# A change to a kernel

A Trainium2 kernel in raw Bass. Each change is traced through the code before it is run; then its result is given, and at the end why.

## The inputs

From the reference program:

~~~python
D_MODEL = 1024
BATCH = 1
SEQ = 1024
DEPTH = 1
DEC_BATCH = 8
DEC_SEQ = 4
PAST_LEN = 2048
PAGE_SIZE = 128
N_HEADS = 8
QK_NOPE = 64
QK_ROPE = 32
V_HEAD = 64
Q_RANK = 384
KV_RANK = 256
CONV_CH = 512
CONV_WIDTH = 31
D_ATT = N_HEADS * V_HEAD
D_MIX = D_ATT + CONV_CH
D_IN = Q_RANK + KV_RANK + QK_ROPE + 2 * CONV_CH
D_FF = 2816
PLE_DIM = 256
ROPE_BASE = 10000.0
EPS = 1e-6
Q_BLOCK = 128
SCALE = (QK_NOPE + QK_ROPE) ** -0.5
NEG_INF = -1e30
kernel_name = 'hymba_mla_conformer_macaron_ple_step'
~~~

The reference program's inputs, by name, type and shape:

~~~text
x_prompt: float32 [1, 1024, 1024]
x_sample: float32 [8, 4, 1024]
cache_ckv: float32 [1, 160, 128, 256]
cache_kpe: float32 [1, 160, 128, 32]
state_conv: float32 [1, 8, 30, 512]
page_table: int32 [8, 16]
p_prompt: float32 [1, 1, 1024, 256]
p_sample: float32 [1, 8, 4, 256]
g_ff1: float32 [1, 1024]
w1_gate: float32 [1, 1024, 2816]
w1_up: float32 [1, 1024, 2816]
w1_down: float32 [1, 2816, 1024]
g_mix: float32 [1, 1024]
w_in: float32 [1, 1024, 1696]
g_q: float32 [1, 384]
w_q_up: float32 [1, 384, 8, 96]
g_kv: float32 [1, 256]
w_uk: float32 [1, 256, 8, 64]
w_uv: float32 [1, 256, 8, 64]
conv_w: float32 [1, 31, 512]
conv_b: float32 [1, 512]
g_cn: float32 [1, 512]
b_cn: float32 [1, 512]
w_o: float32 [1, 1024, 1024]
g_ff2: float32 [1, 1024]
w2_gate: float32 [1, 1024, 2816]
w2_up: float32 [1, 1024, 2816]
w2_down: float32 [1, 2816, 1024]
g_ple: float32 [1, 1024]
w_pg: float32 [1, 1024, 1024]
b_pg: float32 [1, 1024]
w_pp: float32 [1, 256, 1024]
g_final: float32 [1024]
~~~

## The kernel

This version passes the check below. Parts that the changes do not touch are left out, as marked.

~~~python
from contextlib import ExitStack
import concourse.bass as bass
from concourse import mybir
P = 128
D_MODEL, SEQ, DEC_B, DEC_T = 1024, 1024, 8, 4
ROWS = SEQ + DEC_B * DEC_T
NRB = 3
RB = ROWS // NRB
KC = D_MODEL // P
D_FF = 2816
GROUPS = D_FF // (2 * P)
Q_RANK, KV_RANK, ROPE, NOPE, VH = 384, 256, 32, 64, 64
QC, VC = Q_RANK // P, KV_RANK // P
HEADS = 8
PAIRS = HEADS // 2
CONV_CH, TAPS = 512, 31
CC = CONV_CH // P
HIST = TAPS - 1
PAGE, N_PAGES = 128, 16
PAST = PAGE * N_PAGES
TH = HEADS * DEC_T
NEW = DEC_B * DEC_T
QB = SEQ // P
SCALE = (NOPE + ROPE) ** -0.5
EPS = 1e-6
RAW = 2
RING = 6
FFN_SLOTS = GROUPS * 6
WIN_TILES = 14
N_FF1 = 0
N_WIN = N_FF1 + FFN_SLOTS
N_WO = N_WIN + WIN_TILES
N_FF2 = N_WO + KC
N_PLE = N_FF2 + FFN_SLOTS
PLE_ORDER = ["pp0", "g0", "p0", "p1", "p2", "g1", "g2", "g3", "pp1", "g4", "g5", "g6", "g7"]
PLE_RING = {"pp0": 4, "g0": 5, "g1": 0, "g2": 1, "g3": 2, "pp1": 3, "g4": 5, "g5": 0, "g6": 1, "g7": 2}
N_ALL = N_PLE + len(PLE_ORDER)
FF2_RING = N_FF2 % RING
G_FF1, G_MIX, G_FF2, G_PLE, G_FIN = (KC * i for i in range(5))
G_Q = 5 * KC
G_KV = G_Q + QC
G_CN = G_KV + VC
B_CN = G_CN + CC
B_CONV = B_CN + CC
B_PG = B_CONV + CC
W_CONV = B_PG + KC
N_GAINS = W_CONV + CC * TAPS
PW_PE = 0
PW_NOPE = PW_PE + QC * 2 * ROPE
PW_UK = PW_NOPE + QC * P
PW_UV = PW_UK + VC * P
PW_UKT = PW_UV + VC * P
PW = PW_UKT + 2 * KV_RANK
DOWN = NRB * KC
T_FF1 = 0
T_WIN = T_FF1 + 6 * GROUPS
T_FF2 = T_WIN + CC * NRB
T_PLE = T_FF2 + 6 * GROUPS
Y_NORM1 = 0
Y_FF1 = Y_NORM1 + NRB
Y_WIN = Y_FF1 + DOWN * GROUPS + 2
WIN_SINGLES = ([(0, 0), (1, 0), (2, 0), "sum", (3, 0)] + [(j, r) for r in (1, 2) for j in range(4)]
               + [(j, r) for j in (4, 5) for r in range(NRB)])
Y_LAT = Y_WIN + len(WIN_SINGLES)
Y_LN = Y_LAT + 2 * NRB
Y_WO = Y_LN + 2 * NRB
WO_ORDER = ([(o, r) for o in (0, 1) for r in range(NRB)] + [(o, 0) for o in range(2, 8)]
# ... lines 68 to 70 left out
Y_PLE = Y_FF2 + DOWN * GROUPS + NRB
PLE_TILES = [(4 * half + i, r) for half in range(2) for r in range(NRB) for i in range(4)]
C96 = 3
K96 = (KV_RANK + ROPE) // C96
TOK = 256
TILES = PAST // TOK
LAST = 2 * TILES - 1
PPT = TOK // PAGE
LAT = KV_RANK + ROPE
BUFS = 4
LOOP_TAPS = QB
Z_PROJ = 12
class Tally:
    def __init__(self, eng, sem):
        self.eng, self.sem, self.n, self.off = eng, sem, 0, 0
    def hit(self, ins):
        ins.then_inc(self.sem, 1)
        self.n += 1
    def sync(self):
        self.eng.wait_ge(self.sem, self.off + self.n)
def program(nc, wstream, pairw, xT, hist, gains, trig, ident_d, tri_d, smask_d, cache,
            wuv_d, ptab_d, yT, ckvT, kpeT, convp, convs):
    f32, f32r, i32 = mybir.dt.float32, mybir.dt.float32r, mybir.dt.int32
    ALU, ACT, AX = mybir.AluOpType, mybir.ActivationFunctionType, mybir.AxisListType
    ctx = ExitStack()
    def scope():
        return ExitStack()
    def sb(st, name, shape, dt=f32):
        return st.enter_context(nc.sbuf_tensor(name, shape, dt))
    ident = sb(ctx, "ident", [P, P])
    ones = sb(ctx, "ones", [P, P])
    gain = sb(ctx, "gain", [P, N_GAINS])
# ... lines 103 to 120 left out
    SS = sb(zs, "SS", [P, 2, TOK + NEW])
# ... lines 122 to 129 left out
    sqs = sb(zb, "sqs", [P, QC, RB])
    vext = sb(zb, "vext", [P, CC, HIST + SEQ])
    vs = sb(zb, "vs", [P, CC, DEC_B, HIST + DEC_T])
# ... lines 133 to 157 left out
    V = sb(zc, "V", [P, QB, P])
# ... lines 159 to 174 left out
    PT = sb(zo, "PT", [P, 2, 2, SEQ])
    sb(zo, "pad_o2", [P, CC * ROWS - 4 * SEQ + CC * ROWS])
    cacc = sb(zo, "cacc", [P, CC, ROWS])
    zo.close()
    zb.close()
    ps = ctx.enter_context(nc.psum_tensor("ps", [P, 8, 512], f32))
    psf = ps[:, :, :].rearrange("p b n -> p (b n)")
    def sem(name):
        return ctx.enter_context(nc.semaphore(name))
    x_in = [sem(f"x_in{r}") for r in range(NRB)]
    const_in = sem("const_in")
    hist_in = sem("hist_in")
    raw_in = [sem(f"raw_in{i}") for i in range(RAW)]
    ready0 = sem("ready0")
# ... lines 189 to 197 left out
    n32_ready, n_high, n_ready = sem("n32_ready"), sem("n_high"), sem("n_ready")
# ... lines 199 to 210 left out
        sem(n) for n in ("ln_red", "ln_cent", "ln_sq", "ln_root", "ln_scaled", "ln_act", "ln_hi", "ln_lo"))
    c_in = [sem(f"c_in{i}") for i in range(BUFS)]
    c_used = sem("c_used")
    wuv_in = sem("wuv_in")
    lt_ready, lt_done = sem("lt_ready"), sem("lt_done")
    ss_ready, ss_max, ss_exp = sem("ss_ready"), sem("ss_max"), sem("ss_exp")
    pt_ready, pt_done = sem("pt_ready"), sem("pt_done")
    acc_done, olat_ready = sem("acc_done"), sem("olat_ready")
    ot_ready, ot_done = sem("ot_ready"), sem("ot_done")
    out_state = sem("out_state")
    dve_step, act_step = sem("dve_step"), sem("act_step")
    def rows(r):
        return slice(r * RB, (r + 1) * RB)
    def kap(i):
        return i if i < 4 else 4 + 2 * (i - 4)
    def load_tile(eng, n, seqs):
        if n >= BUFS:
            eng.wait_ge(c_used, n - BUFS + 1)
        grp, c = divmod(n, TILES)
        for j in seqs:
            for pg in range(PPT):
                at = (4 * grp + j) * N_PAGES + PPT * c + pg
                page = eng.value_load(ptab[0:1, at:at + 1], min_val=0, max_val=cache.shape[0] - 1)
                eng.dma_start(ctile[n % BUFS][:, j, pg, :], cache[page]).then_inc(c_in[n % BUFS], 16)
    block = ctx.enter_context(nc.Block())
    @block.sync
    def _(sp):
        for r in range(NRB):
            sp.dma_start(h[:, :, rows(r)], xT[:, :, rows(r)]).then_inc(x_in[r], 16)
            if r == 0:
                for s in range(RAW):
                    sp.dma_start(raw[s][:, :], wstream[s]).then_inc(raw_in[s], 16)
                sp.dma_start(gain[:, :], gains).then_inc(const_in, 16)
        sp.dma_start(ident[:, :], ident_d).then_inc(const_in, 16)
        sp.dma_start(tri[:, :], tri_d).then_inc(const_in, 16)
        sp.dma_start(smask[:, :, :], smask_d).then_inc(const_in, 16)
        sp.dma_start(ptab[:, :], ptab_d).then_inc(const_in, 16)
        with sp.Fori(0, (N_WO - RAW) // RAW) as g:
            for s in range(RAW):
# ... lines 250 to 254 left out
        with sp.Fori(1, PAIRS) as p:
            sp.wait_ge(proj_ready, Z_PROJ * p)
            sp.dma_start(pw[:, :], pairw[p]).then_inc(pw_in, 16)
        sp.wait_ge(const_in, 5 * 16)
        sp.wait_ge(proj_ready, Z_PROJ * PAIRS)
        load_tile(sp, 0, (0, 1, 2, 3))
        sp.wait_ge(rope_done, PAIRS)
        load_tile(sp, 1, (0, 1, 2, 3))
        sp.dma_start(wuv[:, :, :], wuv_d).then_inc(wuv_in, 16)
        sp.wait_ge(av_ready, PAIRS * QB)
        for n in range(2, LAST + 1):
            load_tile(sp, n, (0, 1, 2))
        sp.wait_ge(c_used, LAST + 1)
        for s in range(RAW):
            sp.dma_start(raw[(N_WO + s) % RAW][:, :], wstream[N_WO + s]).then_inc(raw_in[(N_WO + s) % RAW], 16)
# ... lines 270 to 278 left out
    def _(pool):
        nc.gpsimd.memset(ones[:, :], 1.0).then_inc(ready0, 1)
        nc.gpsimd.memset(stat[:, 23:24], EPS).then_inc(ready0, 1)
        nc.gpsimd.memset(stat[:, 16:17], 0.0).then_inc(pair_free, 2)
        nc.gpsimd.memset(stat[:, 17:18], 0.0).then_inc(one_free, 4)
        nc.gpsimd.memset(stat[:, 18:19], 0.0).then_inc(proj_free, 4)
        nc.gpsimd.memset(stat[:, 19:20], 0.0).then_inc(s_free, 2)
        nc.gpsimd.memset(stat[:, 20:21], 0.0).then_inc(t4_done, 1)
        nc.gpsimd.memset(stat[:, 21:22], 0.0).then_inc(t5_done, 1)
        nc.gpsimd.memset(stat[:, 22:23], 0.0).then_inc(av_lo, 2)
        pool.wait_ge(n_ready, 2 * NRB)
        nc.gpsimd.memset(vext[:, :, 0:HIST], 0.0).then_inc(ready0, 1)
        for c in range(CC):
            pool.dma_start(vs[:, c, :, 0:HIST], hist[:, c]).then_inc(hist_in, 16)
        pool.wait_ge(lat_norm, 2 * NRB)
        pool.dma_start(ckvT, ckv[:, :, :]).then_inc(out_state, 16)
        pool.wait_ge(kpe_ready, 1)
        pool.dma_start(kpeT, kpe[:, :]).then_inc(out_state, 16)
        pool.wait_ge(hist_in, 16 * CC)
        pool.wait_ge(pair_free, 2 + T_FF2)
        pool.dma_start(convp, vext[:, :, SEQ:SEQ + HIST]).then_inc(out_state, 16)
        for c in range(CC):
            pool.dma_start(convs[:, c], vs[:, c, :, DEC_T:DEC_T + HIST]).then_inc(out_state, 16)
        for r in range(NRB):
            pool.wait_ge(n32_ready, 4 * NRB + r + 1)
            pool.dma_start(yT[:, :, rows(r)], n32[:, :, :]).then_inc(y_out, 16)
        pool.wait_ge(y_out, 16 * NRB)
        pool.wait_ge(out_state, 16 * (3 + CC))
    @block.tensor
    def _(pe):
        def split_product(out, w_h, w_l, x_h, x_l, first, last):
            nc.tensor.matmul(out, w_l, x_h, start=first, stop=False)
            nc.tensor.matmul(out, w_h, x_l, start=False, stop=False)
            return nc.tensor.matmul(out, w_h, x_h, start=False, stop=last)
        def contract(out, ring, r, chunks=KC, src=(n_hi, n_lo), cols=0):
            for c in range(chunks):
                w = slice(cols + c * P, cols + (c + 1) * P)
                last = split_product(out, whi[ring][:, w], wlo[ring][:, w], src[0][:, c, rows(r)],
                                     src[1][:, c, rows(r)], c == 0, c == chunks - 1)
            return last
        def row_sum(y, wait_sem, wait_val, src):
            pe.wait_ge(wait_sem, wait_val)
            pe.wait_ge(one_free, y + 1)
            nc.tensor.matmul(ps[:, 4 + y % 4, 0:RB], ones[:, :], src, start=True, stop=True).then_inc(one_ready, 1)
        def norm_sum(norm, r, y):
            row_sum(y, sq_summed, NRB * norm + r + 1, red[:, :])
        def ffn(n0, t0, y0, norm, ring0):
            t0h = t0 - (CC * NRB if t0 else 0)
            def body(g, first, last):
                def hidden(t):
                    r, f = divmod(t, 2)
                    pe.wait_ge(w_split, 6 * g + (n0 + 2 * f + 1))
                    pe.wait_ge(n_ready, NRB * norm + r + 1)
                    pe.wait_ge(pair_free, 6 * g + (t0 + t + 1))
                    b = 2 * ((t0 + t) % 2)
                    contract(ps[:, b, 0:RB], (ring0 + 2 * f) % RING, r)
                    pe.wait_ge(w_split, 6 * g + (n0 + 2 * f + 2))
                    contract(ps[:, b + 1, 0:RB], (ring0 + 2 * f + 1) % RING, r).then_inc(pair_ready, 1)
                def down_part(o, r, f, y):
                    s = (ring0 + 4 + f) % RING
                    w = slice(o * P, (o + 1) * P)
                    return split_product(ps[:, 4 + y % 4, 0:RB], whi[s][:, w], wlo[s][:, w],
                                         hid_hi[:, f, rows(r)], hid_lo[:, f, rows(r)], f == 0, f == 1)
# ... lines 342 to 378 left out
            body(GROUPS - 1, False, True)
        pe.wait_ge(ready0, 2)
        norm_sum(0, 0, Y_NORM1)
        norm_sum(0, 1, Y_NORM1 + 1)
# ... lines 383 to 394 left out
        for c in range(CC):
            for r in range(NRB):
# ... lines 397 to 403 left out
                if 0 <= x < 2 * NRB:
                    row_sum(y, lat_red, x + 1, sqs[:, 0, :])
                    y += 1
        pe.wait_ge(const_in, 5 * 16)
        with pe.Fori(0, PAIRS) as p:
            pe.wait_ge(pw_in, 16 * p + 16)
            def proj(z, m, n, kc, col, width, rhs, col0=0):
                out = ps[0:m, 4 + z % 4, col0:col0 + n]
                for c in range(kc):
                    last = nc.tensor.matmul(out, pw[:, col + c * width:col + (c + 1) * width], rhs(c),
                                            start=(c == 0), stop=(c == kc - 1))
                return last
            for z in range(3):
                if z == 2:
                    pe.wait_ge(av_lo, QB * p + 2)
                pe.wait_ge(proj_free, Z_PROJ * p + (z + 1))
                proj(z, 2 * ROPE, RB, QC, PW_PE, 2 * ROPE, lambda c: cq[:, c, rows(z)]).then_inc(proj_ready, 1)
# ... lines 421 to 447 left out
            def scores(i):
                for hh in range(2):
                    pe.wait_ge(s_free, 2 * QB * p + (2 * i + hh + 1))
                    w = (i + 1) * P
                    for c in range(0, w, 512):
                        e = min(w, c + 512)
                        last = nc.tensor.matmul(psf[:, hh * 1024 + c:hh * 1024 + e], q[:, hh, i * P:(i + 1) * P],
                                                k[:, hh, c:e], start=True, stop=True)
                    last.then_inc(s_ready, 1)
            def transposes(i):
                for hh in range(2):
                    pe.wait_ge(p_norm, 2 * QB * p + (2 * i + hh + 1))
                    for c in range(0, i + 1, 4):
                        if i < 4:
# ... lines 462 to 464 left out
                        ready, done = ((t4_ready, t4_done), (t5_ready, t5_done))[bank - 4]
                        pe.wait_ge(done, 12 * p + (idx + 1))
                        for j in range(c, min(i + 1, c + 4)):
                            last = nc.tensor.transpose(ps[:, bank, (j - c) * P:(j - c + 1) * P],
                                                       pr[:, i % 2, hh, j * P:(j + 1) * P], ident[:, :])
                        last.then_inc(ready, 1)
            def values(i):
                pe.wait_ge(t4_done, 12 * p + (1 + kap(i + 1)))
                pe.wait_ge(t5_done, 12 * p + (1 + kap(i + 1)))
                pe.wait_ge(av_lo, QB * p + (i + 1))
                for j in range(i + 1):
                    for hh in range(2):
                        last = nc.tensor.matmul(ps[VH * hh:VH * (hh + 1), 6 + i % 2, 0:P],
                                                V[:, j, VH * hh:VH * (hh + 1)], PT[:, i % 2, hh, j * P:(j + 1) * P],
                                                start=(j == 0), stop=(j == i))
                last.then_inc(av_ready, 1)
# ... lines 481 to 488 left out
        def latents_T(n, j):
            x = 4 * n + j
            if x >= 2:
                pe.wait_ge(lt_done, x - 1)
            for pg in range(PPT):
                for c in range(C96):
                    last = nc.tensor.transpose(ps[0:K96, 2 * (x % 2) + pg, c * P:(c + 1) * P],
                                               ctile[n % BUFS][:, j, pg, c * K96:(c + 1) * K96], ident[:, :])
            last.then_inc(lt_ready, 1)
# ... lines 498 to 516 left out
        def sample_probs_T(n):
            pe.wait_ge(ss_exp, n + 1)
            if n:
                pe.wait_ge(pt_done, n)
            for pg in range(PPT):
                last = nc.tensor.transpose(ps[:, 6, pg * P:(pg + 1) * P], SS[:, n % 2, pg * P:(pg + 1) * P],
                                           ident[:, :])
            if n % TILES == TILES - 1:
                last = nc.tensor.transpose(ps[0:NEW, 6, TOK:TOK + P], SS[:, n % 2, TOK:TOK + NEW], ident[:, :])
            last.then_inc(pt_ready, 1)
# ... lines 527 to 544 left out
        def outputs_T(grp):
            pe.wait_ge(olat_ready, grp + 1)
            pe.wait_ge(ot_done, grp + 1)
            for c in range(VC):
                last = nc.tensor.transpose(ps[:, 7, KV_RANK + c * P:KV_RANK + (c + 1) * P], olat[:, c * P:(c + 1) * P],
                                           ident[:, :])
            last.then_inc(ot_ready, 1)
# ... lines 552 to 618 left out
    def _(act):
        step = Tally(act, act_step)
        def high(n, ring, idx=None, add=0):
            act.wait_ge(raw_in[n % RAW], 16 * (n // RAW + 1) + 8 * add)
            nc.scalar.activation(whi[ring][:, :], raw[n % RAW][:, :], ACT.Copy).then_inc(w_hi, 1)
        def squares(norm, r, sem_, val, src=h, dst=sq, ready=sq_ready, summed=sq_summed):
            act.wait_ge(sem_, val)
            kk = NRB * norm + r
            if kk:
                act.wait_ge(summed, kk)
            nc.scalar.activation(dst[:, :, :], src[:, :, rows(r)], ACT.Square).then_inc(ready, 1)
        def norm_high(norm, r):
            act.wait_ge(n32_ready, NRB * norm + r + 1)
            nc.scalar.activation(n_hi[:, :, rows(r)], n32[:, :, :], ACT.Copy).then_inc(n_high, 1)
        def norm_root(norm, r, y, then_high=True):
            act.wait_ge(one_ready, y + 1)
            if norm == 4 and r:
                act.wait_ge(n32_ready, NRB * norm + r)
            nc.scalar.activation(rstd[:, :], ps[:, 4 + y % 4, 0:RB], ACT.Sqrt, scale=1.0 / D_MODEL,
                                 bias=stat[:, 23:24]).then_inc(root, 1)
            if norm < 4 and then_high:
                norm_high(norm, r)
        def ffn(n0, t0, y0, norm, ring0, nexts):
            def body(g, first, last):
                def hidden(t):
                    r, f = divmod(t, 2)
                    act.wait_ge(pair_ready, 6 * g + (t0 + t + 1))
                    act.wait_ge(pair_free, 6 * g + (t0 + t + 1))
                    nc.scalar.activation(gact[:, t % 2, :], ps[:, 2 * ((t0 + t) % 2), 0:RB], ACT.Silu)\
                        .then_inc(act_gate, 1)
                    act.wait_ge(pair_free, 6 * g + (t0 + t + 3))
                    nc.scalar.activation(hid_hi[:, f, rows(r)], prod[:, t % 2, :], ACT.Copy).then_inc(hid_high, 1)
                def next_high(i):
                    if not last:
                        high(n0 + 6 + i, (ring0 + i) % RING, add=6 * g)
                    elif i < len(nexts):
                        high(*nexts[i])
# ... lines 656 to 685 left out
            body(GROUPS - 1, False, True)
        act.wait_ge(ready0, 2)
        high(N_FF1, 0)
        high(N_FF1 + 1, 1)
# ... lines 690 to 700 left out
        def lat_squares(m, r):
            n_src, c = ((cq, QC), (ckv, VC))[m]
            act.wait_ge(one_free, 4 + Y_WIN + WIN_SINGLES.index((4, 2)) + 1)
            if NRB * m + r:
                act.wait_ge(lat_norm, NRB * m + r)
            nc.scalar.activation(sqs[:, 0:c, :], n_src[:, :, rows(r)], ACT.Square).then_inc(lat_sq, 1)
        def gate(c, r):
            t = T_WIN + c * NRB + r
            act.wait_ge(pair_ready, t + 1)
            b = 2 * (t % 2) + 1
            if r < NRB - 1:
                nc.scalar.activation(vext[:, c, HIST + r * RB:HIST + (r + 1) * RB], ps[:, b, 0:RB], ACT.Sigmoid)\
                    .then_inc(act_gate, 1)
            else:
                nc.scalar.activation(vext[:, c, HIST + r * RB:HIST + SEQ], ps[:, b, 0:SEQ - r * RB], ACT.Sigmoid)
                nc.scalar.activation(vs[:, c, :, HIST:HIST + DEC_T],
                                     ps[:, b, SEQ - r * RB:RB].rearrange("p (b t) -> p b t", b=DEC_B), ACT.Sigmoid)\
                    .then_inc(act_gate, 1)
        def lat_root_(x):
            m, r = divmod(x, NRB)
            y = Y_LAT + x
            act.wait_ge(one_ready, y + 1)
            nc.scalar.activation(sqs[:, 1, :], ps[:, 4 + y % 4, 0:RB], ACT.Sqrt, scale=1.0 / (P * (QC, VC)[m]),
                                 bias=stat[:, 23:24]).then_inc(lat_root, 1)
# ... lines 725 to 738 left out
        with act.Fori(0, PAIRS) as p:
            def evac(z, dsts):
                act.wait_ge(proj_ready, Z_PROJ * p + (z + 1))
                for d, s in dsts:
                    last = nc.scalar.activation(d, s, ACT.Copy)
                last.then_inc(proj_free, 1)
# ... lines 745 to 759 left out
            def untile(i):
                for x in range(1 if i < 4 else 2):
                    act.wait_ge(t4_ready, 12 * p + (kap(i) + x + 1))
                    n = min(i + 1, 4) * P
                    nc.scalar.activation(PT[:, i % 2, x, 0:n], ps[:, 4, 0:n], ACT.Copy).then_inc(t4_done, 1)
            def high_av(i):
                act.wait_ge(av_ready, QB * p + (i + 1))
                nc.scalar.activation(n_hi[:, p, i * P:(i + 1) * P], ps[:, 6 + i % 2, 0:P], ACT.Copy).then_inc(av_hi, 1)
            for i in range(QB):
                if i:
                    untile(i - 1)
                for hh in range(2):
                    u = 2 * i + hh
                    act.wait_ge(s_max, 2 * QB * p + (u + 1))
                    w = (i + 1) * P
                    nc.scalar.activation(pr[:, i % 2, hh, 0:w], psf[:, 1024 * hh:1024 * hh + w], ACT.Exp,
# ... lines 776 to 780 left out
            high_av(QB - 1)
        act.wait_ge(const_in, 5 * 16)
        def latents_out(n, j):
            if n >= 2:
                act.wait_ge(ss_ready, n - 1)
            x = 4 * n + j
            act.wait_ge(lt_ready, x + 1)
            b = 2 * (x % 2)
            nc.scalar.activation(ttile[n % 2][:, j, :, :].rearrange("p c (g t) -> p g c t", g=PPT),
                                 ps[0:K96, b:b + 2, 0:C96 * P].rearrange("p g (c t) -> p g c t", c=C96), ACT.Copy)\
                .then_inc(lt_done, 1)
        def probs_out(n):
            act.wait_ge(pt_ready, n + 1)
            if n >= 2:
                act.wait_ge(c_used, n - 1)
            if n % TILES == TILES - 1:
                nc.scalar.activation(PT2[0:NEW, n % 2, PPT, :], ps[0:NEW, 6, TOK:TOK + P], ACT.Copy)
            nc.scalar.activation(PT2[:, n % 2, 0:PPT, :], ps[:, 6, 0:TOK].rearrange("p (g t) -> p g t", g=PPT), ACT.Copy)\
                .then_inc(pt_done, 1)
        def sample_exp(n):
            act.wait_ge(ss_max, n + 1)
            if n >= 2:
                act.wait_ge(pt_ready, n - 1)
                act.wait_ge(acc_done, n - 1)
            m, e, neg = n % 2, (n - 1) % 2, stat[:, 2 + n % 2:3 + n % 2]
            if n % TILES:
                nc.scalar.activation(stat[:, 4 + m:5 + m], stat[:, e:e + 1], ACT.Exp, bias=neg, scale=SCALE)
            w = TOK + (NEW if n % TILES == TILES - 1 else 0)
            nc.scalar.activation(SS[:, m, 0:w], ps[:, 4 + m, 0:w], ACT.Exp, bias=neg, scale=SCALE,
                                 accum_out=stat[:, 6 + m:7 + m]).then_inc(ss_exp, 1)
        act.wait_ge(av_ready, PAIRS * QB)
        load_tile(act, 2, (3,))
        load_tile(act, 3, (3,))
        for n in range(LAST + 3):
            for j in range(4):
                if n <= LAST:
                    latents_out(n, j)
                if j == 1 and n >= 2:
                    probs_out(n - 2)
            if 1 <= n <= LAST + 1:
                sample_exp(n - 1)
            if BUFS <= n + 2 <= LAST:
                load_tile(act, n + 2, (3,))
        act.wait_ge(av_ready, PAIRS * QB + 1)
        nc.scalar.activation(n_hi[:, 0:PAIRS, SEQ:ROWS], ps[:, 6, 0:PAIRS * NEW].rearrange("p (a n) -> p a n", a=PAIRS),
                             ACT.Copy).then_inc(av_hi, 1)
        for r in range(NRB):
            act.wait_ge(ln_cent, r + 1)
            nc.scalar.activation(lnsq[:, :, :], cacc[:, :, rows(r)], ACT.Square).then_inc(ln_sq, 1)
            y = Y_LN + 2 * r + 1
            act.wait_ge(one_ready, y + 1)
            nc.scalar.activation(sqs[:, 2, :], ps[:, 4 + y % 4, 0:RB], ACT.Sqrt, scale=1.0 / CONV_CH,
# ... lines 833 to 838 left out
            act.wait_ge(ln_act, CC * (r + 1))
            nc.scalar.activation(n_hi[:, CC:KC, rows(r)], cacc[:, :, rows(r)], ACT.Copy).then_inc(ln_hi, 1)
        for o in range(KC):
            if o >= RING:
                act.wait_ge(one_ready, Y_WO + NRB * (o - RING + 1))
            high(N_WO + o, (N_WO + o) % RING)
        def wo_y(tile):
            return Y_WO + WO_ORDER.index(tile)
# ... lines 847 to 865 left out
        for i, (o, r) in enumerate(PLE_TILES):
# ... lines 867 to 869 left out
            nc.scalar.activation(gact[:, t % 2, :], ps[:, 2 * (t % 2), 0:RB], ACT.Sigmoid,
                                 bias=gain[:, B_PG + o:B_PG + o + 1]).then_inc(act_gate, 1)
            if i == 2:
                norm_root(3, 2, Y_PLE - 1)
# ... lines 874 to 883 left out
    def _(ve):
        step = Tally(ve, dve_step)
        def low(n, ring, add=0):
            ve.wait_ge(w_hi, n + 1 + add)
            nc.vector.tensor_tensor(wlo[ring][:, :], raw[n % RAW][:, :], whi[ring][:, :].bitcast(f32), ALU.subtract)\
                .then_inc(w_split, 1)
        def norm_sum(norm, r, y):
            ve.wait_ge(sq_ready, NRB * norm + r + 1)
            if y is not None:
                ve.wait_ge(one_ready, y + 1)
            nc.vector.tensor_reduce(red[:, :], sq[:, :, :].rearrange("p c n -> p n c"), AX.X, ALU.add)\
                .then_inc(sq_summed, 1)
        def norm_recip(norm, r):
            ve.wait_ge(root, NRB * norm + r + 1)
            nc.vector.reciprocal(rstd[:, :], rstd[:, :]).then_inc(one_free, 1)
# ... lines 899 to 913 left out
        def add_tile(o, r, y, factor, base=0):
            ve.wait_ge(one_ready, base + (y + 1))
            nc.vector.scalar_tensor_tensor(out=h[:, o, rows(r)], in0=ps[:, 4 + y % 4, 0:RB], scalar=factor,
                                           in1=h[:, o, rows(r)], op0=ALU.mult, op1=ALU.add).then_inc(one_free, 1)
        def ffn(n0, t0, y0, norm, ring0, nexts, g_this, g_next):
            t0h = t0 - (CC * NRB if t0 else 0)
            def body(g, first, last):
                def hidden(t):
                    r, f = divmod(t, 2)
                    ve.wait_ge(act_gate, 6 * g + (t0 + t + 1))
                    nc.vector.tensor_tensor(prod[:, t % 2, :], gact[:, t % 2, :],
                                            ps[:, 2 * ((t0 + t) % 2) + 1, 0:RB], ALU.mult).then_inc(pair_free, 1)
                    ve.wait_ge(hid_high, 6 * g + (t0h + t + 1))
                    nc.vector.tensor_tensor(hid_lo[:, f, rows(r)], prod[:, t % 2, :],
                                            hid_hi[:, f, rows(r)].bitcast(f32), ALU.subtract).then_inc(hid_ready, 1)
                def next_low(i):
                    if not last:
                        low(n0 + 6 + i, (ring0 + i) % RING, 6 * g)
                    elif i < len(nexts):
                        low(*nexts[i])
                def adds(r, lo, hi):
                    for o in range(lo, hi):
                        add_tile(o, r, y0 + KC * r + (r if last else 0) + o, 0.5, DOWN * g)
# ... lines 937 to 973 left out
        norm_sum(0, 0, None)
        ve.wait_ge(const_in, 5 * 16)
        norm_sum(0, 1, Y_NORM1)
        norm_apply(0, 0, Y_NORM1, G_FF1)
# ... lines 978 to 984 left out
        def take(j, r):
            yy = Y_WIN + WIN_SINGLES.index((j, r))
            ve.wait_ge(one_ready, yy + 1)
            dst = (cq[:, j, rows(r)] if j < QC else ckv[:, j - QC, rows(r)] if j < QC + VC else kpe[:, rows(r)])
            src = ps[:, 4 + yy % 4, 0:RB] if j < QC + VC else ps[0:ROPE, 4 + yy % 4, 0:RB]
            nc.vector.tensor_copy(dst, src).then_inc(one_free, 1)
        def lat_sum(m, r):
            ve.wait_ge(lat_sq, NRB * m + r + 1)
            for x in range(1, (QC, VC)[m]):
                last = nc.vector.tensor_tensor(sqs[:, 0, :], sqs[:, 0, :], sqs[:, x, :], ALU.add)
                if x < (QC, VC)[m] - 1:
                    step.hit(last)
                    step.sync()
            last.then_inc(lat_red, 1)
        def lat_apply(m, r):
            src, c, g0 = ((cq, QC, G_Q), (ckv, VC, G_KV))[m]
            yy = Y_LAT + NRB * m + r
            ve.wait_ge(lat_root, NRB * m + r + 1)
            nc.vector.reciprocal(sqs[:, 1, :], sqs[:, 1, :]).then_inc(one_free, 1)
            ve.wait_ge(one_free, 4 + yy + 1)
            for x in range(c):
                last = nc.vector.scalar_tensor_tensor(out=src[:, x, rows(r)], in0=src[:, x, rows(r)],
                                                      scalar=gain[:, g0 + x:g0 + x + 1], in1=sqs[:, 1, :],
                                                      op0=ALU.mult, op1=ALU.mult)
            last.then_inc(lat_norm, 1)
        def glu(c, r):
# ... lines 1011 to 1013 left out
            if r < NRB - 1:
                v = vext[:, c, HIST + r * RB:HIST + (r + 1) * RB]
                nc.vector.tensor_tensor(v, v, ps[:, b, 0:RB], ALU.mult).then_inc(pair_free, 1)
            else:
                v = vext[:, c, HIST + r * RB:HIST + SEQ]
                nc.vector.tensor_tensor(v, v, ps[:, b, 0:SEQ - r * RB], ALU.mult)
                v = vs[:, c, :, HIST:HIST + DEC_T]
                nc.vector.tensor_tensor(v, v, ps[:, b, SEQ - r * RB:RB].rearrange("p (b t) -> p b t", b=DEC_B),
                                        ALU.mult).then_inc(pair_free, 1)
        for tile in WIN_SINGLES:
            if tile == "sum":
# ... lines 1025 to 1052 left out
        S0, S1 = ckv[:, 0, SEQ:ROWS], ckv[:, 1, SEQ:ROWS]
        for dst, src in ((newT[:, 0, :], S0[0:K96]), (newT[0:32, 1, :], S0[K96:P]), (newT[32:64, 1, :], S1[0:32]),
                         (newT[64:K96, 1, :], S1[32:64]), (newT[0:64, 2, :], S1[64:P]),
                         (newT[64:K96, 2, :], kpe[:, SEQ:ROWS])):
            nc.vector.tensor_copy(dst, src)
        nc.vector.tensor_copy(k[NOPE:NOPE + ROPE, 0, :], kpe[:, 0:SEQ])
        nc.vector.tensor_copy(k[NOPE:NOPE + ROPE, 1, :], kpe[:, 0:SEQ]).then_inc(kpe_ready, 1)
        ve.wait_ge(ready0, 3)
        ve.wait_ge(hist_in, 16 * CC)
        per_pair = 3 + 2 + 2 * LOOP_TAPS + 16 * 3
        done_before = step.n
        with ve.Fori(0, PAIRS) as p:
            step.off = per_pair * p
            ve.wait_ge(proj_free, Z_PROJ * p + (4 + 3))
            nc.vector.memset(stat[:, 22:23], 0.0)
            step.hit(nc.vector.stream_shuffle(qsw[:, :], qraw[:, :], swap))
            step.sync()
            step.hit(nc.vector.tensor_tensor(qraw[:, :], qraw[:, :], cs[:, 0, :], ALU.mult))
            step.hit(nc.vector.tensor_tensor(qsw[:, :], qsw[:, :], cs[:, 1, :], ALU.mult))
            step.sync()
            nc.vector.tensor_tensor(q[NOPE:NOPE + ROPE, 0, :], qraw[0:ROPE, :], qsw[0:ROPE, :], ALU.add)
            nc.vector.tensor_tensor(q[NOPE:NOPE + ROPE, 1, :], qraw[ROPE:2 * ROPE, :], qsw[ROPE:2 * ROPE, :],
                                    ALU.add).then_inc(rope_done, 1)
            ve.wait_ge(rope_done, p + 1)
            for hh in range(2):
                step.hit(nc.vector.tensor_copy(qabs[NOPE:K96, 2, :, bass.ds(8 * p + 4 * hh, 4)],
                                               q[NOPE:NOPE + ROPE, hh, SEQ:ROWS].rearrange("p (b t) -> p b t", b=DEC_B)))
            def tap(x):
                w = gain[:, bass.ds(p * TAPS + (W_CONV + x), 1)]
                out_s = cacc[:, p, SEQ:ROWS].rearrange("p (b t) -> p b t", b=DEC_B)
                if x == 0:
                    b = gain[:, bass.ds(p + B_CONV, 1)]
                    step.hit(nc.vector.tensor_scalar(cacc[:, p, 0:SEQ], vext[:, p, 0:SEQ], w, b, ALU.mult, ALU.add))
                    step.hit(nc.vector.tensor_scalar(out_s, vs[:, p, :, 0:DEC_T], w, b, ALU.mult, ALU.add))
                else:
                    step.sync()
                    step.hit(nc.vector.scalar_tensor_tensor(out=cacc[:, p, 0:SEQ], in0=vext[:, p, x:x + SEQ],
                                                            scalar=w, in1=cacc[:, p, 0:SEQ], op0=ALU.mult, op1=ALU.add))
                    step.hit(nc.vector.scalar_tensor_tensor(out=out_s, in0=vs[:, p, :, x:x + DEC_T], scalar=w,
                                                            in1=out_s, op0=ALU.mult, op1=ALU.add))
            def untile(i):
                for x in range(1 if i < 4 else 2):
                    ve.wait_ge(t5_ready, 12 * p + (kap(i) + x + 1))
                    if i < 4:
                        nc.vector.tensor_copy(PT[:, i % 2, 1, 0:(i + 1) * P], ps[:, 5, 0:(i + 1) * P])\
                            .then_inc(t5_done, 1)
                    else:
                        nc.vector.tensor_copy(PT[:, i % 2, x, 512:(i + 1) * P], ps[:, 5, 0:(i - 3) * P])\
                            .then_inc(t5_done, 1)
            def low_av(i):
                ve.wait_ge(av_hi, QB * p + (i + 1))
                nc.vector.tensor_tensor(n_lo[:, p, i * P:(i + 1) * P], ps[:, 6 + i % 2, 0:P],
                                        n_hi[:, p, i * P:(i + 1) * P].bitcast(f32), ALU.subtract).then_inc(av_lo, 1)
            for i in range(QB):
                for hh in range(2):
                    u = 2 * i + hh
                    ve.wait_ge(s_ready, 2 * QB * p + (u + 1))
                    diag = psf[:, 1024 * hh + i * P:1024 * hh + (i + 1) * P]
                    step.hit(nc.vector.tensor_tensor(diag, diag, tri[:, :], ALU.add))
                    step.sync()
                    step.hit(nc.vector.reduce_max(stat[:, u % 4:u % 4 + 1], psf[:, 1024 * hh:1024 * hh + (i + 1) * P], AX.X))
                    step.sync()
                    nc.vector.tensor_scalar(stat[:, 4 + u % 4:5 + u % 4], stat[:, u % 4:u % 4 + 1], -SCALE, None,
                                            ALU.mult).then_inc(s_max, 1)
                if i:
                    untile(i - 1)
                tap(i)
                for hh in range(2):
                    u = 2 * i + hh
                    ve.wait_ge(s_free, 2 * QB * p + (2 + u + 1))
                    step.hit(nc.vector.reciprocal(stat[:, 12 + u % 4:13 + u % 4], stat[:, 8 + u % 4:9 + u % 4]))
                    step.sync()
                    w = (i + 1) * P
                    nc.vector.tensor_scalar(pr[:, i % 2, hh, 0:w], pr[:, i % 2, hh, 0:w],
                                            stat[:, 12 + u % 4:13 + u % 4], None, ALU.mult).then_inc(p_norm, 1)
                if i:
                    low_av(i - 1)
            untile(QB - 1)
            low_av(QB - 1)
            assert step.n - done_before == per_pair, (step.n - done_before, per_pair)
        step.off = 0
        step.n = done_before + per_pair * PAIRS
        step.sync()
        taps = [(c, x) for x in range(LOOP_TAPS, TAPS) for c in range(CC)]
        written = [0] * CC
        def convolve(n):
            for c, x in taps[:n]:
                w = gain[:, W_CONV + c * TAPS + x:W_CONV + c * TAPS + x + 1]
                if written[c]:
                    ve.wait_ge(dve_step, written[c])
                step.hit(nc.vector.scalar_tensor_tensor(out=cacc[:, c, 0:SEQ], in0=vext[:, c, x:x + SEQ], scalar=w,
                                                        in1=cacc[:, c, 0:SEQ], op0=ALU.mult, op1=ALU.add))
                out_s = cacc[:, c, SEQ:ROWS].rearrange("p (b t) -> p b t", b=DEC_B)
                step.hit(nc.vector.scalar_tensor_tensor(out=out_s, in0=vs[:, c, :, x:x + DEC_T], scalar=w,
                                                        in1=out_s, op0=ALU.mult, op1=ALU.add))
                written[c] = step.n
            del taps[:n]
        def sample_max(n):
            m, e = n % 2, (n - 1) % 2
            ve.wait_ge(ss_ready, n + 1)
            bank = ps[:, 4 + m, :]
            w = TOK
            if n % TILES == TILES - 1:
                w += NEW
                step.hit(nc.vector.tensor_tensor(bank[:, TOK:w], bank[:, TOK:w], smask[:, n // TILES, :], ALU.add))
                step.sync()
            if n >= 1:
                ve.wait_ge(ss_exp, n)
            if n % TILES:
                step.hit(nc.vector.reduce_max(stat[:, 10:11], bank[:, 0:w], AX.X))
                step.sync()
                step.hit(nc.vector.tensor_tensor(stat[:, m:m + 1], stat[:, 10:11], stat[:, e:e + 1], ALU.max))
            else:
                step.hit(nc.vector.reduce_max(stat[:, m:m + 1], bank[:, 0:w], AX.X))
            step.sync()
            nc.vector.tensor_scalar(stat[:, 2 + m:3 + m], stat[:, m:m + 1], -SCALE, None, ALU.mult).then_inc(ss_max, 1)
        def accumulate(n):
            m, e = n % 2, (n - 1) % 2
            ve.wait_ge(c_used, n + 1)
            alpha, total, before = (stat[:, x:x + 1] for x in (4 + m, 8 + m, 8 + e))
            if n % TILES:
                step.hit(nc.vector.scalar_tensor_tensor(out=total, in0=before, scalar=alpha,
                                                        in1=stat[:, 6 + m:7 + m], op0=ALU.mult, op1=ALU.add))
                nc.vector.scalar_tensor_tensor(out=olat[:, :], in0=olat[:, :], scalar=alpha, in1=ps[:, 7, 0:KV_RANK],
                                               op0=ALU.mult, op1=ALU.add).then_inc(acc_done, 1)
            else:
                step.hit(nc.vector.tensor_copy(total, stat[:, 6 + m:7 + m]))
                nc.vector.tensor_copy(olat[:, :], ps[:, 7, 0:KV_RANK]).then_inc(acc_done, 1)
            ve.wait_ge(acc_done, n + 1)
            if n % TILES == TILES - 1:
                step.sync()
                step.hit(nc.vector.reciprocal(stat[:, 12:13], total))
                step.sync()
                nc.vector.tensor_scalar(olat[:, :], olat[:, :], stat[:, 12:13], None, ALU.mult).then_inc(olat_ready, 1)
        def take_outputs(grp):
            ve.wait_ge(ot_ready, grp + 2)
            nc.vector.tensor_copy(olatT[:, :, grp, :], ps[:, 7, KV_RANK:2 * KV_RANK].rearrange("p (c n) -> p c n", c=VC))\
                .then_inc(ot_done, 1)
        ve.wait_ge(ot_ready, 1)
        nc.vector.tensor_copy(ckvnew[:, :], ps[0:NEW, 7, KV_RANK:2 * KV_RANK]).then_inc(ot_done, 1)
        for n in range(LAST + 3):
            convolve(3)
            if 1 <= n <= LAST + 1:
                sample_max(n - 1)
            convolve(3)
            if n == TILES + 2:
                take_outputs(0)
            if n >= 2:
                accumulate(n - 2)
        take_outputs(1)
        assert not taps
        ve.wait_ge(av_hi, PAIRS * QB + 1)
        nc.vector.tensor_tensor(n_lo[:, 0:PAIRS, SEQ:ROWS], ps[:, 6, 0:PAIRS * NEW].rearrange("p (a n) -> p a n", a=PAIRS),
                                n_hi[:, 0:PAIRS, SEQ:ROWS].bitcast(f32), ALU.subtract).then_inc(av_lo, 1)
        step.sync()
        for r in range(NRB):
            c = cacc[:, :, rows(r)]
            for m in range(2):
                y = Y_LN + 2 * r + m
                if m == 0:
                    src = c
                    if r:
                        ve.wait_ge(ln_lo, r)
                else:
                    ve.wait_ge(ln_sq, r + 1)
                    src = lnsq[:, :, :]
                nc.vector.tensor_reduce(sqs[:, 0, :], src.rearrange("p c n -> p n c"), AX.X, ALU.add).then_inc(ln_red, 1)
                ve.wait_ge(one_ready, y + 1)
                if m == 0:
# ... lines 1222 to 1226 left out
                else:
                    ve.wait_ge(ln_root, r + 1)
                    nc.vector.reciprocal(sqs[:, 2, :], sqs[:, 2, :]).then_inc(one_free, 1)
                    ve.wait_ge(one_free, 4 + y + 1)
                    nc.vector.tensor_tensor(c, c, sqs[:, 2:3, :].broadcast_to([P, CC, RB]), ALU.mult)\
# ... lines 1232 to 1237 left out
        def wo_y(tile):
            return Y_WO + WO_ORDER.index(tile)
# ... lines 1240 to 1287 left out
def kernel(x_prompt, x_sample, cache_ckv, cache_kpe, state_conv, page_table, p_prompt, p_sample,
# ... lines 1289 to 1295 left out
    def A(x):
        return np.asarray(x)
    def by_chunk(v):
        return A(v).reshape(-1, P).T
    def cols(w):
        w = A(w)
        kk, nn = w.shape[0] // P, w.shape[1] // P
        return w.reshape(kk, P, nn, P).transpose(2, 1, 0, 3).reshape(nn, P, kk * P)
    def ffn_slots(wg, wu, wd):
        g, u, d = cols(wg[0]), cols(wu[0]), A(wd[0]).reshape(-1, P, D_MODEL)
        s = np.stack([g[0::2], u[0::2], g[1::2], u[1::2], d[0::2], d[1::2]], axis=1)
        return s.reshape(-1, P, 1024)
# ... lines 1308 to 1339 left out
    pos = np.concatenate([np.arange(SEQ), np.tile(PAST + np.arange(DEC_T), DEC_B)]).astype(f)
    ang = (pos[:, None] * inv[None, :]).astype(f).T
    cos, sin = np.cos(ang), np.sin(ang)
    trig = np.stack([np.tile(np.concatenate([cos, cos]), (2, 1)), np.tile(np.concatenate([-sin, sin]), (2, 1))], axis=1)
# ... lines 1344 to 1359 left out
    for name, a in ins.items():
        a = np.ascontiguousarray(a)
        arrays[f"in_{name}"] = a
        args.append(nc.dram_tensor(f"in_{name}", a.shape, mybir.dt.from_np(a.dtype), kind="ExternalInput").ap())
    for name, shape in outs.items():
        args.append(nc.dram_tensor(f"out_{name}", shape, mybir.dt.float32, kind="ExternalOutput").ap())
    program(nc, *args)
    r = run_bass_kernel_spmd(nc, [arrays], core_ids=[0]).results[0]
    def rowsT(a):
        return a.transpose(2, 1, 0).reshape(ROWS, -1)
# ... lines 1370 to 1376 left out
~~~

## The check

Each version is built for the chip and then run in the instruction-level simulator with its race detector on. The run must end, and the outputs must be finite and agree with the reference within bounds. A version can fail by a data race, a semaphore race, a deadlock, NaN or inf, wrong values, a read of memory that it has not written, or a refusal by the build. The simulator fills memory that was never written with NaN and refuses most reads of bytes that still belong to an earlier tile. The race detector takes semaphore waits and drains, with what follows from them, as order. Queue order serves between TensorE's matmuls and transposes, except in the row-tile case below; on another engine it does not order a compute instruction's write after an earlier compute instruction's read, whatever the distance. It also counts as data races, when nothing orders them, two engines on one PSUM bank and 32-partition quadrant, reads included; two matmuls from different row tiles of one tiling mode into one bank and quadrant; and two Pool instructions in which different Q7 cores both read or both write the same 16 partitions, the cores being counted from each operand's start partition. A wait on an engine's compute instruction covers its earlier compute instructions. Most reads of SBUF or PSUM bytes last written under another tensor's name are refused, padding included.

## Change 1, to the kernel above

~~~diff
--- before.py
+++ after.py
@@ -78,7 +78,7 @@
 PPT = TOK // PAGE
 LAT = KV_RANK + ROPE
 BUFS = 4
-LOOP_TAPS = QB
+POOL_FIRST = 8
 Z_PROJ = 12
 class Tally:
     def __init__(self, eng, sem):
@@ -219,16 +219,24 @@
     ot_ready, ot_done = sem("ot_ready"), sem("ot_done")
     out_state = sem("out_state")
     dve_step, act_step = sem("dve_step"), sem("act_step")
+    pool_tap = sem("pool_tap")
     def rows(r):
         return slice(r * RB, (r + 1) * RB)
     def kap(i):
         return i if i < 4 else 4 + 2 * (i - 4)
-    def load_tile(eng, n, seqs):
+    def tap_operands(c, x):
+        def by_seq(a):
+            return a.rearrange("p (b t) -> p b t", b=DEC_B)
+        flat = sqs[:, :, :].rearrange("p c n -> p (c n)")
+        return (((cacc[:, c, 0:SEQ], vext[:, c, x:x + SEQ], flat[:, 0:SEQ]),
+                 (by_seq(cacc[:, c, SEQ:ROWS]), vs[:, c, :, x:x + DEC_T], by_seq(flat[:, SEQ:ROWS]))),
+                gain[:, W_CONV + c * TAPS + x:W_CONV + c * TAPS + x + 1], gain[:, B_CONV + c:B_CONV + c + 1])
+    def load_tile(eng, n, seqs, pages=range(PPT)):
         if n >= BUFS:
             eng.wait_ge(c_used, n - BUFS + 1)
         grp, c = divmod(n, TILES)
         for j in seqs:
-            for pg in range(PPT):
+            for pg in pages:
                 at = (4 * grp + j) * N_PAGES + PPT * c + pg
                 page = eng.value_load(ptab[0:1, at:at + 1], min_val=0, max_val=cache.shape[0] - 1)
                 eng.dma_start(ctile[n % BUFS][:, j, pg, :], cache[page]).then_inc(c_in[n % BUFS], 16)
@@ -299,6 +307,24 @@
         pool.dma_start(convp, vext[:, :, SEQ:SEQ + HIST]).then_inc(out_state, 16)
         for c in range(CC):
             pool.dma_start(convs[:, c], vs[:, c, :, DEC_T:DEC_T + HIST]).then_inc(out_state, 16)
+        done = 0
+        for c, x in [(1, x) for x in range(POOL_FIRST)] + [(c, x) for x in range(TAPS) for c in (2, 3)]:
+            both, w, b = tap_operands(c, x)
+            if x == 0:
+                for acc, src, _ in both:
+                    last = nc.gpsimd.tensor_scalar(acc, src, w, b, ALU.mult, ALU.add)
+                last.then_inc(pool_tap, 1)
+                done += 1
+                continue
+            pool.wait_ge(pool_tap, done)
+            for _, src, product in both:
+                last = nc.gpsimd.tensor_scalar(product, src, w, None, ALU.mult)
+            last.then_inc(pool_tap, 1)
+            pool.wait_ge(pool_tap, done + 1)
+            for acc, _, product in both:
+                last = nc.gpsimd.tensor_tensor(acc, acc, product, ALU.add)
+            last.then_inc(pool_tap, 1)
+            done += 2
         for r in range(NRB):
             pool.wait_ge(n32_ready, 4 * NRB + r + 1)
             pool.dma_start(yT[:, :, rows(r)], n32[:, :, :]).then_inc(y_out, 16)
@@ -817,10 +843,10 @@
                     latents_out(n, j)
                 if j == 1 and n >= 2:
                     probs_out(n - 2)
+                if j % 2 and BUFS <= n + 1 <= LAST:
+                    load_tile(act, n + 1, (3,), (j // 2,))
             if 1 <= n <= LAST + 1:
                 sample_exp(n - 1)
-            if BUFS <= n + 2 <= LAST:
-                load_tile(act, n + 2, (3,))
         act.wait_ge(av_ready, PAIRS * QB + 1)
         nc.scalar.activation(n_hi[:, 0:PAIRS, SEQ:ROWS], ps[:, 6, 0:PAIRS * NEW].rearrange("p (a n) -> p a n", a=PAIRS),
                              ACT.Copy).then_inc(av_hi, 1)
@@ -1059,7 +1085,7 @@
         nc.vector.tensor_copy(k[NOPE:NOPE + ROPE, 1, :], kpe[:, 0:SEQ]).then_inc(kpe_ready, 1)
         ve.wait_ge(ready0, 3)
         ve.wait_ge(hist_in, 16 * CC)
-        per_pair = 3 + 2 + 2 * LOOP_TAPS + 16 * 3
+        per_pair = 3 + 2 + 16 * 3
         done_before = step.n
         with ve.Fori(0, PAIRS) as p:
             step.off = per_pair * p
@@ -1077,19 +1103,6 @@
             for hh in range(2):
                 step.hit(nc.vector.tensor_copy(qabs[NOPE:K96, 2, :, bass.ds(8 * p + 4 * hh, 4)],
                                                q[NOPE:NOPE + ROPE, hh, SEQ:ROWS].rearrange("p (b t) -> p b t", b=DEC_B)))
-            def tap(x):
-                w = gain[:, bass.ds(p * TAPS + (W_CONV + x), 1)]
-                out_s = cacc[:, p, SEQ:ROWS].rearrange("p (b t) -> p b t", b=DEC_B)
-                if x == 0:
-                    b = gain[:, bass.ds(p + B_CONV, 1)]
-                    step.hit(nc.vector.tensor_scalar(cacc[:, p, 0:SEQ], vext[:, p, 0:SEQ], w, b, ALU.mult, ALU.add))
-                    step.hit(nc.vector.tensor_scalar(out_s, vs[:, p, :, 0:DEC_T], w, b, ALU.mult, ALU.add))
-                else:
-                    step.sync()
-                    step.hit(nc.vector.scalar_tensor_tensor(out=cacc[:, p, 0:SEQ], in0=vext[:, p, x:x + SEQ],
-                                                            scalar=w, in1=cacc[:, p, 0:SEQ], op0=ALU.mult, op1=ALU.add))
-                    step.hit(nc.vector.scalar_tensor_tensor(out=out_s, in0=vs[:, p, :, x:x + DEC_T], scalar=w,
-                                                            in1=out_s, op0=ALU.mult, op1=ALU.add))
             def untile(i):
                 for x in range(1 if i < 4 else 2):
                     ve.wait_ge(t5_ready, 12 * p + (kap(i) + x + 1))
@@ -1116,7 +1129,6 @@
                                             ALU.mult).then_inc(s_max, 1)
                 if i:
                     untile(i - 1)
-                tap(i)
                 for hh in range(2):
                     u = 2 * i + hh
                     ve.wait_ge(s_free, 2 * QB * p + (2 + u + 1))
@@ -1133,18 +1145,23 @@
         step.off = 0
         step.n = done_before + per_pair * PAIRS
         step.sync()
-        taps = [(c, x) for x in range(LOOP_TAPS, TAPS) for c in range(CC)]
+        taps = ([(0, x) for x in range(POOL_FIRST)]
+                + [(c, x) for x in range(POOL_FIRST, TAPS) for c in (0, 1)])
         written = [0] * CC
         def convolve(n):
             for c, x in taps[:n]:
-                w = gain[:, W_CONV + c * TAPS + x:W_CONV + c * TAPS + x + 1]
                 if written[c]:
                     ve.wait_ge(dve_step, written[c])
-                step.hit(nc.vector.scalar_tensor_tensor(out=cacc[:, c, 0:SEQ], in0=vext[:, c, x:x + SEQ], scalar=w,
-                                                        in1=cacc[:, c, 0:SEQ], op0=ALU.mult, op1=ALU.add))
-                out_s = cacc[:, c, SEQ:ROWS].rearrange("p (b t) -> p b t", b=DEC_B)
-                step.hit(nc.vector.scalar_tensor_tensor(out=out_s, in0=vs[:, c, :, x:x + DEC_T], scalar=w,
-                                                        in1=out_s, op0=ALU.mult, op1=ALU.add))
+                elif c == 1:
+                    ve.wait_ge(pool_tap, 2 * POOL_FIRST - 1)
+                both, w, b = tap_operands(c, x)
+                for acc, src, _ in both:
+                    if x:
+                        last = nc.vector.scalar_tensor_tensor(out=acc, in0=src, scalar=w, in1=acc, op0=ALU.mult,
+                                                              op1=ALU.add)
+                    else:
+                        last = nc.vector.tensor_scalar(acc, src, w, b, ALU.mult, ALU.add)
+                step.hit(last)
                 written[c] = step.n
             del taps[:n]
         def sample_max(n):
@@ -1191,10 +1208,10 @@
         ve.wait_ge(ot_ready, 1)
         nc.vector.tensor_copy(ckvnew[:, :], ps[0:NEW, 7, KV_RANK:2 * KV_RANK]).then_inc(ot_done, 1)
         for n in range(LAST + 3):
-            convolve(3)
+            convolve(1 + n % 2)
             if 1 <= n <= LAST + 1:
                 sample_max(n - 1)
-            convolve(3)
+            convolve(2 - n % 2)
             if n == TILES + 2:
                 take_outputs(0)
             if n >= 2:
@@ -1205,6 +1222,7 @@
         nc.vector.tensor_tensor(n_lo[:, 0:PAIRS, SEQ:ROWS], ps[:, 6, 0:PAIRS * NEW].rearrange("p (a n) -> p a n", a=PAIRS),
                                 n_hi[:, 0:PAIRS, SEQ:ROWS].bitcast(f32), ALU.subtract).then_inc(av_lo, 1)
         step.sync()
+        ve.wait_ge(pool_tap, 2 * POOL_FIRST - 1 + 2 * (2 * TAPS - 1))
         for r in range(NRB):
             c = cacc[:, :, rows(r)]
             for m in range(2):
~~~

### Trace

1. The hunks in order.
- `LOOP_TAPS` gives way to `POOL_FIRST = 8`.
- New semaphore `pool_tap`; new `tap_operands` (views of `cacc`, `vext`, `vs`, `gain`, and `sqs` flattened as product scratch); `load_tile` gains `pages`.
- Pool gains a tap loop: chunk 1 taps 0 to 7, chunks 2 and 3 taps 0 to 30; it writes `cacc` and `sqs`.
- ScalarE's `load_tile` moves into the `j` loop, one page a call, tile `n + 1`.
- `per_pair` becomes 53.
- `tap` and its call leave VectorE's `Fori`.
- `taps` and `convolve` are rewritten, with a `pool_tap` wait for chunk 1.
- `convolve` sizes become `1 + n % 2` and `2 - n % 2`.
- A `pool_tap` wait is added before the layer norm loop.

2. Counts. RB = 352, TILES = 8, LAST = 15. `taps` has 8 + 23 × 2 = 54 entries; 18 trips of 3 taps give 54, so `assert not taps` holds. Hits in the `Fori`: 1 + 2 + 2 + 16 × 2 + 16 = 53, equal to `per_pair`. Pool: chunk 1 gives 1 + 7 × 2 = 15 = `2 * POOL_FIRST - 1`; chunks 2 and 3 give 61 each; total 137 = 15 + 122, the final wait value. `flat` holds 3 × 352 = 1056 = ROWS columns, in bounds. Tap 30 reads `vext[:, c, 30:1054]` of 1054 columns and `vs[..., 30:34]` of 34.

3. Do Pool's inputs stand ready? `pool.wait_ge(pair_free, 2 + T_FF2)` is 2 + 78 = 80, the last `glu`, whose wait covers earlier VectorE writes of `vext` and `vs`. `hist_in` is waited for. `gain` follows from VectorE's `const_in` wait through `lat_norm`. For `sqs`, `pool.wait_ge(lat_norm, 2 * NRB)` covers the last `lat_apply`, which follows `lat_root` and, through `one_ready`, the last `row_sum` read of `sqs[:, 0, :]`. The next use of `sqs` after Pool's taps is the layer norm, behind `pool_tap` 137. The history columns come from Pool's own `memset(vext[:, :, 0:HIST], 0.0).then_inc(ready0, 1)`; no printed Pool line waits for `ready0` 3, and VectorE's `ve.wait_ge(ready0, 3)` comes after the `kpe_ready` increment. Tap (1, 0) reads those columns, so this order is not shown on the printed lines.

4. Order inside Pool's loop. Trip (1, 0): two writes, `pool_tap` 1. Trip (1, 1): wait 1, products, 2; wait 2, adds, 3. Trip (1, 7): wait 13, ends at 15. Trips (2, 0) and (3, 0) carry no wait, write other chunks, and reach 17. Trip (2, 1) waits for 17, which covers the adds of (1, 7) that read the scratch. The last trip (3, 30) waits for 135 and 136 and ends at 137. All operands start at partition 0, so each Q7 core keeps its own 16 partitions. All are SBUF fp32, which Pool may reach; whether the builder takes `tensor_scalar` with `[P, 1]` pointers on Pool, the Trainium skill does not say.

5. When does Pool first write `cacc`, and what else lives in those bytes? Its gates are `n_ready` 6, `lat_norm` 6, `kpe_ready` 1, `hist_in` 64 and `pair_free` 80, all met before the attention loop begins. So chunk 1 of `cacc` is written at the start of pair 0, and chunks 2 and 3 soon after. The allocation in `zo` reads `PT = sb(zo, "PT", [P, 2, 2, SEQ])`, then `sb(zo, "pad_o2", [P, CC * ROWS - 4 * SEQ + CC * ROWS])`, then `cacc`. PT is 4096 floats, the pad 128 + 4224 = 4352, so `cacc` sits at offset 8448 from PT, behind both. PT and `cacc` are live in one scope and are disjoint. The pad places `cacc` on a third region of CC × ROWS floats counted from PT; which earlier tensor owned it is in lines left out.

6. What did the removed `tap` guarantee? In pair p it wrote only chunk p, with tap 0 after `proj_free` ≥ 12p + 7 and after `s_ready` ≥ 16p + 2. The scores of pair p follow its projections on TensorE, so chunk p was first written only after pair p's projections. The change drops both waits for chunks 1 to 3: Pool writes with no wait on `proj_ready`, `proj_free` or `s_ready`. Are the old bytes under `cacc` dead by Pool's gates? `cq` and `ckv` are read in every pair's projections, so the old chunk 0 write in pair 0 shows that at least chunk 0's bytes are not theirs. The region has the size of half of `n_hi` or `n_lo`. A region whose last use is before attention is covered by `pair_free` 80 and `kpe_ready`: the last `w_in` matmul precedes `pair_ready`, and `glu` follows it (partly left out). The rope tables `cs` are read in every pair, so they cannot lie under chunk 0 either. The printed lines show no attention tensor overlapping chunks 1 to 3.

7. VectorE's `convolve`. Tap (0, 0) initialises chunk 0 after `step.sync()`; later taps wait on `dve_step` at `written[0]`, a hit on the second instruction, covering the first. Entry 9 is (1, 8): `written[1]` is 0, so it waits for `pool_tap` 15, after Pool's last chunk 1 add. Pool never returns to chunk 1. The removed block's `step.sync()` stood between `untile(i - 1)` or the `s_max` instruction and the reciprocals. The reciprocal writes `stat[:, 12 + u % 4]`, last read by the `p_norm` instruction of u − 4; the syncs after the mask add and `reduce_max` of later blocks cover it. The `qabs` copies are covered by the first sync of block 0. Each neighbour keeps an order.

8. ScalarE's loads. Trip n loads tile n + 1 for n = 3 to 14, tiles 4 to 15, page 0 at j = 1 and page 1 at j = 3: two DMAs a tile as before, so `c_in` still gains 128 a tile. The wait is `c_used` ≥ n − 2, tiles up to n − 3 consumed. Tile n − 3's `probs_out` ran in trip n − 1, so ScalarE has already supplied it. Does TensorE need tile n + 1 before ScalarE issues its load? At j = 1 ScalarE has done `latents_out(n, 0)`, `(n, 1)` and `probs_out(n - 2)`. At j = 3 it needs `lt_ready` for (n, 2) and (n, 3), which need tile n and `lt_done`. After it, `sample_exp(n - 1)` needs scores of n − 1. TensorE's loop order is left out; with banks limited by `lt_done` ≥ x − 1, `latents_T(n + 1, 0)` waits for `lt_done` 4n + 3, which ScalarE gives at j = 2, and page 1 follows at j = 3 once (n, 3) is ready, which TensorE issues earlier. The wait on `c_used` n − 2 needs the values of tile n − 3 issued before `latents_T(n + 1, 0)`; `probs_out(n - 2)` needs `c_used` n − 3 and `pt_ready` n − 1 in the same stretch, a pipeline one step behind. A cycle is possible only in an unseen order.

9. Weighing. Counts agree, the tap order is sound and no printed cycle exists. One gap stands on printed lines: step 3. Pool's memset of `vext[:, :, 0:HIST]` is followed by a Pool read at tap (1, 0) with no wait that covers it. The Trainium skill, page "GPSIMD Engine Reference", states that consecutive Pool instructions are no barrier between cores but are served in order by each core, and here each core reads the partitions it wrote. The check denies queue order for a write after a read; this is a read after a write on the same cores, but the check lists only waits and drains as order off TensorE. The `convp` DMA reads columns 1024 onward, so no earlier Pool line read these columns. Unless an unseen `ready0` wait feeds `pair_free`, `lat_norm` or `kpe_ready`, the pair is unordered on every schedule and is met at Pool's first tap. The forecast is a data race, with the overlay under `cacc` a second route to failure.

Verdict before the run: it fails with a data race (chance of passing: 42 in 100).

### Result

The version failed with a data race.

~~~text
RaceCondition: Single-core race (core 0)
READ(vext) without proper synchronization with prior op WRITE(vext) which is Pool instruction #14, but this READ is only synchronized with Pool instructions through #8.
Prior Instruction I-1568 :  PL Memset wait:S[n_ready]>=6 out=[dt.float32@vext_set:[[4216, 128], [1054, 4], [1, 30]]] mode=Const constant=0  update:S[ready0]++1
Current Instruction I-1584 :  PL TensorScalarPtr out=[dt.float32@cacc_set+1056:[[4224, 128], [1, 1024]]] in=[dt.float32@vext_set+1054:[[4216, 128], [1, 1024]], dt.float32@gain_set+96:[[189, 128], [1, 1]], dt.float32@gain_set+54:[[189, 128], [1, 1]]] op0=AluOpType.mult reverse0=False op1=AluOpType.add reverse1=False apply_transpose=False is_tensor_scalar_addr=False is_scalar_tensor_tensor=False is_tensor_tensor_scan=False negate_second_output=False 
~~~

## Trying a fix

Step 3 found it. I-1568 is the memset of `vext[:, :, 0:HIST]`, Pool instruction #14; I-1584 is tap (1, 0), reading from offset 1054, chunk 1's first column. Pool's waits reach only #8. The new loop must wait for `ready0` 3; the other inputs have waits.

~~~diff
--- before.py
+++ after.py
@@ -308,4 +308,5 @@
         for c in range(CC):
             pool.dma_start(convs[:, c], vs[:, c, :, DEC_T:DEC_T + HIST]).then_inc(out_state, 16)
+        pool.wait_ge(ready0, 3)
         done = 0
         for c, x in [(1, x) for x in range(POOL_FIRST)] + [(c, x) for x in range(TAPS) for c in (2, 3)]:
~~~

The third `ready0` increment sits on the memset itself, so the wait orders every Pool tap after the zeroed columns. It adds no increment and cannot block, since all three increments come from earlier Pool lines. No count moves. What remains is what this fault may have hidden: left-out owners of the bytes under `cacc` or `sqs` during attention, and TensorE's unseen order against the moved loads. Passing is more likely than not. Chance of passing: 74 in 100.

The patched version passed the check.

The run confirms that the race is gone and that no second fault stood behind it in the simulator; the patched version was not run on a chip. The wait cures the fault with the order that was missing. It gives up no part of the change: only Pool stops for its own earlier memset. Left-out lines bear on the forecast's remaining risks alone.

## Why change 1 failed

The deciding rule is the check's: off TensorE, waits and drains give order, and here queue order did not order a read after a write. Before the change VectorE read these columns behind `ve.wait_ge(ready0, 3)`.

Harm on a chip is not settled. The Trainium skill, page "GPSIMD Engine Reference", warns of stale reads between different Q7 cores; here each core reads partitions it wrote itself.

The trace in hindsight. Step 3 decided it, and step 9 followed it to the forecast; the message settles step 9's doubt, since no unseen wait covers the memset.

Step 7 errs in one detail: for `x == 0` the removed `tap` called no `step.sync()`, so at `i` = 0 it put no sync between the `s_max` instruction and the reciprocals. The failure did not turn on this.

Steps 5, 6 and 8 rested in part on left-out lines. The patched version keeps the early `cacc` writes, the `sqs` scratch and the moved `load_tile`, so neither the overlay route nor a cycle showed in the simulator. The builder took `tensor_scalar` with `[P, 1]` pointers on Pool, which step 4 had left open.

To carry over. When a read moves to another engine, list the waits that the old reader had for each writer of those bytes and check that the new engine has them too, or has a drain or another wait from which the same order follows, including when the writer is an earlier instruction on that same non-TensorE queue.
